# A change to a kernel

A Trainium2 kernel in Tile. Each change is traced through the code before it is run; then its result is given, and at the end why.

## The inputs

From the reference program:

~~~python
D_MODEL = 1024
BATCH = 1
SEQ = 1024
DEPTH = 2
DEC_BATCH = 1
DEC_SEQ = 64
PAST_LEN = 256
CHUNK = 64
Q_BLOCK = 128
H_G = 4
DV_G = D_MODEL // (2 * H_G)
DK_G = DV_G // 2
GATE_RANK = 16
GATE_NORMALIZER = 16.0
H_D = 4
DH_D = D_MODEL // (4 * H_D)
NUM_BUCKETS = 32
MAX_DISTANCE = 128
D_FF = 2816
CONV_W = 3
EPS = 1e-6
PROJ_SPLITS = (H_G * DK_G, H_G * DK_G, H_G * DV_G, H_G * DV_G, GATE_RANK,
               H_D * 2 * DH_D, H_D * 2 * DH_D, H_D * 2 * DH_D)
D_PROJ = sum(PROJ_SPLITS)
MIX_WIDTH = H_G * DV_G + H_D * 2 * DH_D
kernel_name = "hybrid_gla_diffattn_streaming_step"
_drawn_inputs = setup_inputs
def setup_inputs(seed: int = 0) -> dict:
    key = jax.random.key(seed)
    ks = jax.random.split(key, 24)
    nrm = lambda k, shape, s=1.0: jax.random.normal(k, shape, jnp.float32) * s
    F2 = 2 * D_FF
    return {
        "x_prompt": nrm(ks[0], (BATCH, SEQ, D_MODEL)),
        "x_sample": nrm(ks[1], (DEC_BATCH, DEC_SEQ, D_MODEL)),
        "cache_k": nrm(ks[2], (DEPTH, DEC_BATCH, H_D, PAST_LEN, 2 * DH_D)),
        "cache_v": nrm(ks[3], (DEPTH, DEC_BATCH, H_D, PAST_LEN, 2 * DH_D)),
        "state_gla": nrm(ks[4], (DEPTH, DEC_BATCH, H_G, DK_G, DV_G)),
        "state_conv": nrm(ks[5], (DEPTH, DEC_BATCH, CONV_W - 1, F2)),
        "t5_table": nrm(ks[6], (NUM_BUCKETS, H_D), 0.5),
        "w_in": nrm(ks[7], (DEPTH, D_MODEL, D_PROJ), D_MODEL ** -0.5),
        "w_gate_up": nrm(ks[8], (DEPTH, GATE_RANK, H_G * DK_G), GATE_RANK ** -0.5),
        "b_gate_up": nrm(ks[9], (DEPTH, H_G * DK_G), 0.1),
        "gla_norm": 1.0 + nrm(ks[10], (DEPTH, DV_G), 0.02),
        "lam_params": nrm(ks[11], (DEPTH, 4, DH_D), 0.1),
        "diff_norm": 1.0 + nrm(ks[12], (DEPTH, 2 * DH_D), 0.02),
        "w_out": nrm(ks[13], (DEPTH, MIX_WIDTH, D_MODEL), MIX_WIDTH ** -0.5),
        "ln_mix_pre": 1.0 + nrm(ks[14], (DEPTH, D_MODEL), 0.02),
        "ln_mix_post": 1.0 + nrm(ks[15], (DEPTH, D_MODEL), 0.02),
        "ln_ffn_pre": 1.0 + nrm(ks[16], (DEPTH, D_MODEL), 0.02),
        "ln_ffn_post": 1.0 + nrm(ks[17], (DEPTH, D_MODEL), 0.02),
        "w_ffn_up": nrm(ks[18], (DEPTH, D_MODEL, F2), D_MODEL ** -0.5),
        "conv_w": nrm(ks[19], (DEPTH, CONV_W, F2), CONV_W ** -0.5),
        "conv_b": nrm(ks[20], (DEPTH, F2), 0.01),
        "w_ffn_down": nrm(ks[21], (DEPTH, D_FF, D_MODEL), D_FF ** -0.5),
    }
def setup_inputs(seed=0):
    import zlib
    import numpy as np
    out = dict(_drawn_inputs(seed))
    spreads = {}
    factors = {'gla_norm': 3.712, 'diff_norm': 3.032, 'ln_ffn_post': 3.202, 'conv_b': 4.112}
    for name, (base, spread) in spreads.items():
        noise = np.random.default_rng([zlib.crc32(name.encode()), seed]).standard_normal(out[name].shape)
        drawn = base * np.exp(spread * noise) if base else spread * noise
        out[name] = __import__('jax').numpy.asarray(drawn.astype(out[name].dtype))
    for name, factor in factors.items():
        out[name] = (out[name] * factor).astype(out[name].dtype)
    return out
~~~

## The kernel

This version passes the check below. Parts that the changes do not touch are left out, as marked.

~~~python
import math
from collections import deque
from contextlib import ExitStack
import concourse.bass as bass
import concourse.tile as tile
from concourse import mybir
from concourse.masks import make_identity
from concourse._compat import with_exitstack
F32 = mybir.dt.float32
F32R = mybir.dt.float32r
U8 = mybir.dt.uint8
AF = mybir.ActivationFunctionType
ALU = mybir.AluOpType
AX = mybir.AxisListType
D = 1024
# ... lines 16 to 18 left out
T = SEQ + DEC
DEPTH = 2
# ... lines 21 to 37 left out
def hybrid_kernel(ctx: ExitStack, tc: tile.TileContext,
# ... lines 39 to 45 left out
    sb = ctx.enter_context(tc.tile_pool(name="sb", bufs=1))
# ... lines 47 to 49 left out
    XH = sb.tile([128, 8, T], F32R, name="XH")
    XL = sb.tile([128, 8, T], F32R, name="XL")
    MH = sb.tile([128, 4, T], F32R, name="MH")
    ML = sb.tile([128, 4, T], F32R, name="ML")
    WH = sb.tile([128, 4 * WSLOT], F32R, name="WH")
    WL = sb.tile([128, 4 * WSLOT], F32R, name="WL")
    RAW = sb.tile([128, 2 * WSLOT], F32, name="RAW")
    ACC = sb.tile([128, 8 * T], F32, name="ACC")
    IDR = sb.tile([128, 128], F32R, name="IDR")
    IDN = sb.tile([128, 128], F32, name="IDN")
    RB = sb.tile([128, T], F32, name="RB")
    SQ = sb.tile([128, T], F32, name="SQ")
    TMP = sb.tile([128, 3088], F32, name="TMP")
    OGT = sb.tile([128, 768], F32, name="OGT")
    MSK = sb.tile([128, 2, 128], U8, name="MSK")
    VC = sb.tile([128, DEPTH, 300], F32, name="VC")
    CO = sb.tile([128, 2, 2, 44], F32, name="CO")
    HALO = sb.tile([128, 4, 2], F32, name="HALO")
    ONE = sb.tile([128, 1], F32, name="ONE")
    NEGH = sb.tile([128, 4], F32, name="NEGH")
    RS = sb.tile([128, 9], F32, name="RS")
    SML = sb.tile([128, 64], F32, name="SML")
    LAM = sb.tile([128, DEPTH], F32, name="LAM")
    PS = pp.tile([128, 8, 512], F32, name="PS")
    XS = dr.tile([128, 8, T], F32, name="XS")
    QSd = dr.tile([4, 2, 128, T], F32, name="QSd")
    KSd = dr.tile([4, 2, 128, NK], F32, name="KSd")
    VSd = dr.tile([T, 512], F32, name="VSd")
    BNR = dr.tile([2, 129 * 766], F32, name="BNR")
# ... lines 79 to 85 stand in the diff
            n *= d
        clock["pe"] += max(0.107, n / 2400.0) if rhs.dtype == F32R else max(0.214, n / 600.0)
        nc.tensor.matmul(out, lhsT, rhs, **kw)
    def flip(out, in_, idn):
# ... lines 90 to 96 stand in the diff
    side = deque()
    ring = {"banks": (0, 1, 2), "i": 0}
    def bank():
        b = ring["banks"][ring["i"] % len(ring["banks"])]
        ring["i"] += 1
        return b
    def defer(fn):
        pend.append(fn)
        while len(pend) > 1:
            pend.pop(0)()
# ... lines 107 to 130 stand in the diff
        units.append((dma, slot))
        return len(units) - 1
    def fm_unit(w, c0, slot):
        return add_unit(lambda raw: nc.sync.dma_start(
            raw[:, :1024].rearrange("p (k c) -> p k c", k=8),
            w[:, c0:c0 + 128].rearrange("(k p) c -> p k c", p=128)), slot)
    def slab_units(w, c0, slot, extra=None):
        first = len(units)
        wd = 256 + (16 if extra is not None else 0)
        for half in range(2):
            def dma(raw, half=half):
                r = raw[:, :4 * wd].rearrange("p (k c) -> p k c", k=4)
                src = w[half * 512:half * 512 + 512].rearrange("(k p) c -> p k c", p=128)
                nc.sync.dma_start(r[:, :, :256], src[:, :, c0:c0 + 256])
                if extra is not None:
                    nc.sync.dma_start(r[:, :, 256:], src[:, :, extra:extra + 16])
            add_unit(dma, slot + half)
            units[-1] = (dma, slot + half, 4 * wd)
        return first
    def down_unit(w, r0, slot):
        return add_unit(lambda raw: nc.sync.dma_start(raw[:, :1024], w[r0:r0 + 128, :]), slot)
    def fetch(n):
        while st["dma"] <= min(n, len(units) - 1):
            u = st["dma"]
            units[u][0](RAW[:, (u % 2) * WSLOT:(u % 2 + 1) * WSLOT])
            st["dma"] += 1
# ... lines 157 to 161 left out
    def want(n):
        n = min(n, len(units) - 1)
        while st["prep"] <= n:
            u = st["prep"]
            fetch(u)
            w = units[u][2] if len(units[u]) > 2 else 1024
            src = RAW[:, (u % 2) * WSLOT:(u % 2) * WSLOT + w]
            hi, lo = wsl(0, u, 0, w), wsl(1, u, 0, w)
            act(hi, src, AF.Copy)
            V.tensor_tensor(lo, src, f(hi), ALU.subtract)
            st["prep"] += 1
            fetch(u + 1)
    def fm_block(u, g, rhs, evict, after=True):
        t0, n = GROUPS[g]
        b = bank()
# ... lines 177 to 182 left out
        defer(lambda: evict(b))
    def tt(t):
        return t * 128 if t < 8 else T - 128
    def tm_block(u, t, wd, evict):
        t0 = tt(t)
        b = bank()
        i = 0
        for X, w in ((XH, 0), (XL, 0), (XH, 1)):
# ... lines 191 to 194 left out
        defer(lambda: evict(b))
    def xrhs(k, hl, t0, n):
        return (XH, XL)[hl][:, k, t0:t0 + n]
# ... lines 198 to 213 left out
    def vec_cols(l, which):
        s = SQ[:, l * 512:(l + 1) * 512].rearrange("p (a c) -> p a c", a=4)
        for a in which:
# ... lines 217 to 225 left out
    def ln(l, i, k):
        return VC[:, l, 264 + i * 8 + k:265 + i * 8 + k]
# ... lines 228 to 233 left out
    for l in range(DEPTH):
        L = {}
# ... lines 236 to 256 left out
        for j in range(NF):
            order.append(("up", j))
            if j >= 2 and j % 2 == 0 and j <= 18:
                order.append(("dn", j - 2))
        order.append(("dn", 18))
        for kind, j in order:
            if kind == "up":
                L["up", j] = fm_unit(w_ffn_up[l], j * 128, nxt())
                fm_unit(w_ffn_up[l], FF + j * 128, nxt())
            else:
                for i in range(j, j + 2 if j < 18 else NF):
                    L["dn", i] = down_unit(w_ffn_down[l], i * 128, nxt())
        L["order"] = order
        lay.append(L)
    def ssum(g, b):
        for j in range(3):
            t0 = tt(3 * g + j)
            mm(PS[:, b, j:j + 1], SQ[:, t0:t0 + 128], ONE, start=True, stop=True)
    def rstd(g, b, dst):
        V.tensor_scalar(dst, PS[:, b, 0:3], 1.0 / D, EPS, ALU.mult, ALU.add)
        nc.gpsimd.tensor_tensor(dst, dst, NEGH[:, 0:3], ALU.pow)
    def bcast(g, b, src):
        for j in range(3):
            mm(PS[:, b, j * 128:(j + 1) * 128], src[:, j:j + 1].to_broadcast([128, 128]), IDN,
               start=True, stop=True)
        t0, n = GROUPS[g]
        if g < 2:
            act(RB[:, t0:t0 + n], PS[:, b, :n], AF.Copy)
        else:
            act(RB[:, t0:t0 + 256], PS[:, b, :256], AF.Copy)
            act(RB[:, SEQ:T], PS[:, b, 320:384], AF.Copy)
# ... lines 288 to 323 stand in the diff
                r0 = 64 if 3 * g + j == 8 else 0
                for hf in range(2):
                    b = 5 + hf
                    for q in range(4):
                        flip(PS[:, b, q * 128:(q + 1) * 128],
                                            accv[:, hf * 4 + q, tok:tok + 128], IDN)
                    i = (2 * j + hf) % 4
                    o = TMP[:, i * 512:(i + 1) * 512]
                    if hf:
                        V.tensor_copy(o, PS[:, b])
                    else:
                        act(o, PS[:, b], AF.Copy)
                    if r0:
                        nc.sync.dma_start(y_sample[0, :, hf * 512:(hf + 1) * 512], o[64:128])
                    else:
# ... lines 339 to 350 stand in the diff
    WROW = ACC[:, 7168:8192]
    def start_tile(t):
        r0 = 64 if t == 8 else 0
        stg = XST[r0:, t % 3]
        xs = XSC[r0:, t % 2]
        n, t0 = (64, SEQ) if t == 8 else (128, t * 128)
        nc.sync.dma_start(stg, x_sample[0] if t == 8 else x_prompt[0, t * 128:(t + 1) * 128])
        yield
        V.tensor_tensor(xs, stg, WROW[r0:], ALU.mult)
        act(psf[r0:, 6 * 512:8 * 512], stg, AF.Square, accum_out=RS[r0:, t:t + 1])
        def flip4(src, hf, b):
            pv = PS[:, b].rearrange("p (k t) -> p k t", k=4)[:, :, :n]
            for q in range(4):
                k = hf * 4 + q
                flip(pv[:, q], src[:, k * 128:(k + 1) * 128], IDN[r0:, r0:])
            return pv
        for hf in range(2):
            pv = flip4(xs, hf, 4 + hf)
            ks = slice(hf * 4, hf * 4 + 4)
            act(XH[:, ks, t0:t0 + n], pv, AF.Copy)
            V.tensor_tensor(XL[:, ks, t0:t0 + n], pv, f(XH[:, ks, t0:t0 + n]), ALU.subtract)
        r = RS[r0:, t:t + 1]
        V.tensor_scalar(r, r, 1.0 / D, EPS, ALU.mult, ALU.add)
        nc.gpsimd.tensor_tensor(r, r, NEGH[r0:, 0:1], ALU.pow)
        yield
        xt = XTT[:, t % 2].rearrange("p (k t) -> p k t", k=8)
        for hf in range(2):
            pv = flip4(stg, hf, 4 + hf)
            act(xt[:, hf * 4:hf * 4 + 4, :n], pv, AF.Copy)
        nc.sync.dma_start(XS[:, :, t0:t0 + n], xt[:, :, :n])
        yield
    def start_rb(g):
        bcast(g, 3, RS[:, 3 * g:3 * g + 3])
        yield
# ... lines 385 to 388 left out
    def bias_tables():
        for hp in range(2):
            br = SQ[:, 0:766].rearrange("p (h r) -> p h r", h=2)
            tv = TB.rearrange("p (b h) -> p h b", h=4)
            r = 0
            while r < 383:
                bk = t5_bucket(r - 255)
                e = r
                while e < 383 and t5_bucket(e - 255) == bk:
                    e += 1
                V.tensor_tensor(br[:, :, r:e], tv[:, 2 * hp:2 * hp + 2, 15:16].to_broadcast([128, 2, e - r]),
                                tv[:, 2 * hp:2 * hp + 2, bk:bk + 1].to_broadcast([128, 2, e - r]), ALU.subtract)
                r = e
            nc.sync.dma_start(BNR[hp, :128 * 766].rearrange("(p f) -> p f", f=766), SQ[:, 0:766])
            yield 5.0
            for hh in range(2):
                o = hh * 383 + 127
                nc.sync.dma_start(SQ[:, 512 * hh:512 * hh + 256],
                                  BNR[hp, o:o + 128 * 765].rearrange("(p f) -> p f", f=765)[:, :256])
            yield 4.0
            for hh in range(2):
                h = 2 * hp + hh
                bn = SQ[:, 512 * hh:512 * hh + 256]
                V.memset(bn[0:64, 192:256], BIG)
                sp = spill_buf()
                V.tensor_copy(sp[:, 0:256], bn)
                V.tensor_tensor(sp[:, 256:512], bn, f(sp[:, 0:256]), ALU.subtract)
                nc.sync.dma_start(BND[h], f(sp[:, 0:512]))
                yield 1.0
    def lam_cols():
        ORW = SQ[0:1, 386:514]
        V.memset(ORW, 1.0)
        for l in range(DEPTH):
            lam0 = 0.8 - 0.6 * math.exp(-0.3 * l)
            lp = SQ[0:1, 0:256]
            nc.sync.dma_start(lp, lam_params[l:l + 1].rearrange("a b c -> a (b c)"))
            yield 3.5
            pr = SQ[0:1, 256:384].rearrange("p (a c) -> p a c", a=2)
            lq = lp.rearrange("p (a b c) -> p a b c", a=2, b=2)
            V.tensor_tensor(pr, lq[:, :, 0], lq[:, :, 1], ALU.mult)
            e = SQ[0:1, 384:386]
            V.tensor_reduce(e, pr, AX.X, ALU.add)
            yield 1.0
            act(e, e, AF.Exp)
            yield 1.0
            V.tensor_tensor(e[:, 0:1], e[:, 1:2], e[:, 0:1], ALU.subtract)
            V.tensor_scalar(e[:, 0:1], e[:, 0:1], -lam0, None, ALU.add)
            yield 1.0
            mm(PS[:, 3, 0:1], ORW, e[:, 0:1], start=True, stop=True)
            V.tensor_copy(LAM[:, l:l + 1], PS[:, 3, 0:1])
            yield
    TB = sb.tile([128, 128], F32, name="TB")
    def consts():
        m = TMP[:, 0:128]
# ... lines 443 to 454 left out
    T32 = TMP[:, 0:768].rearrange("p (r c) -> p r c", r=2)
    KOUT = TMP[:, 768:1152]
    ASB = TMP[:, 1152:1664].rearrange("p (r h c) -> p r h c", r=2, h=2)
    VEV = TMP[:, 1664:2176].rearrange("p (r c) -> p r c", r=2)
    SPB = TMP[:, 1664:2432]
    OG = OGT.rearrange("p (r c) -> p r c", r=3)
    GDS = TMP[:, 3072:3088]
    WGU = TMP[0:16, 2720:2848]
    SQJ = TMP[:, 2848:2976]
    DECC = TMP[:, 2976:2993]
    GL = TMP[:, 2993:3010]
    def gate(l, p):
        nc.sync.dma_start(WGU, w_gate_up[l, :, p * 128:(p + 1) * 128])
        bg = VC[:, l, 296 + p:297 + p]
        for g in range(3):
            t0, n = GROUPS[g]
            b = 6 + g % 2
            mm(PS[:, b, :n], WGU, GDT[0:16, t0:t0 + n], start=True, stop=True)
            e = [x[:, t0:t0 + n] for x in E]
            act(e[0], PS[:, b, :n], AF.Abs, bias=bg)
            V.tensor_scalar(e[1], PS[:, b, :n], bg, 0.0, ALU.add, ALU.min)
            act(e[0], e[0], AF.Exp, scale=-1.0)
            yield 1.5
        act(E[0], E[0], AF.Ln, bias=1.0)
        yield 2.5
        V.tensor_tensor(E[2], E[1], E[0], ALU.subtract)
        e1, e2, e3 = [x.rearrange("p (c s) -> p c s", s=64) for x in E]
        for c in range(17):
            V.tensor_tensor_scan(e3[:, c], ONE.to_broadcast([128, 64]), e3[:, c], 0.0, ALU.mult, ALU.add)
            if c % 6 == 5:
                yield 1.8
        yield 1.5
        V.tensor_copy(GL, e3[:, :, 63])
        act(E[0], E[2], AF.Exp, scale=1.0 / 16)
        act(E[1], E[2], AF.Exp, scale=-1.0 / 16)
        yield 2.0
        V.tensor_copy(DECC, e1[:, :, 63])
        V.tensor_tensor(E[0], E[0], RB, ALU.mult)
        V.tensor_tensor(e3, GL[:, :, None].to_broadcast([128, 17, 64]), e3, ALU.subtract)
        yield 2.0
        act(E[2], E[2], AF.Exp, scale=1.0 / 16)
        V.tensor_tensor(E[1], E[1], RB, ALU.mult)
        yield 1.5
        V.tensor_tensor(E[2], E[2], RB, ALU.mult)
        done.add(("gate", l, p))
        yield 0.5
    def gla(l, p):
        V.memset(TMP[:, 1152:1664], 0.0)
# ... lines 503 to 512 left out
        def v0(t):
            b = bk(t, 0)
            V.copy_predicated(ASB[:, t % 2], MSK, PS[:, b:b + 2, 0:128])
            act(KE[:, t % 2], PS[:, 3, 0:128], AF.Copy)
# ... lines 517 to 523 left out
        def v1(t):
            if t == 8:
# ... lines 526 to 528 left out
                V.scalar_tensor_tensor(SR[:, 2], src, DECC[:, 16:17], PS[:, bk(t, 1), 128:256], ALU.mult, ALU.add)
                nc.sync.dma_start(gla_sample[l, 0, 2 * p:2 * p + 2].rearrange("h d v -> (h d) v"), SR[:, 2])
                return
            for c in range(2):
                ch = 2 * t + c
                sidx[t, c] = ch % 4
                V.scalar_tensor_tensor(SR[:, (ch + 1) % 4], SR[:, ch % 4], DECC[:, ch:ch + 1],
                                       PS[:, bk(t, c), 128:256], ALU.mult, ALU.add)
# ... lines 537 to 548 left out
        def v2(t):
            ms = SML[:, 8 + 2 * (t % 4):10 + 2 * (t % 4)]
            b = bk(t, 0)
            r = slice(0, 128) if t < 8 else slice(64, 128)
            for h in range(2):
                act(SQJ[r], PS[r, b + h, 256:384], AF.Square, accum_out=ms[r, h:h + 1])
            V.tensor_tensor(OG[r, t % 3].rearrange("p (h c) -> p h c", h=2), PS[r, b:b + 2, 256:384],
                            GR[r, t].rearrange("p (h c) -> p h c", h=2), ALU.mult)
        def v2b(t):
            r = slice(0, 128) if t < 8 else slice(64, 128)
            ms = SML[r, 8 + 2 * (t % 4):10 + 2 * (t % 4)]
            V.tensor_scalar(ms, ms, 1.0 / 128, EPS, ALU.mult, ALU.add)
            nc.gpsimd.tensor_tensor(ms, ms, NEGH[r, 0:2], ALU.pow)
        def v2c(t):
            r = slice(0, 128) if t < 8 else slice(64, 128)
            ms = SML[r, 8 + 2 * (t % 4):10 + 2 * (t % 4)]
            for h in range(2):
                o = OG[r, t % 3, h * 128:(h + 1) * 128]
                V.tensor_scalar(o, o, ms[:, h:h + 1], None, ALU.mult)
# ... lines 568 to 574 left out
        def v3(t):
# ... lines 576 to 579 left out
            act(hi, src, AF.Copy, scale=gn)
            V.scalar_tensor_tensor(ML[:, 2 * p:2 * p + 2, t0:t0 + n], src, gn, f(hi), ALU.mult, ALU.subtract)
        stages = ((v2c, 5), (v1, 2), (v0, 1), (v3, 6), (v2, 3), (v2b, 4), (s3, 5), (s2, 2), (s1, 1), (s0, 0))
        for i in range(9 + 6):
# ... lines 584 to 586 left out
            yield 3.0
    def ev_vg(l, p, t):
        def ev(b):
            act(GV[:, t], PS[:, b, 0:256], AF.Copy, scale=RS[:, t:t + 1])
            if p == 0:
                act(GDS, PS[:, b, 256:272], AF.Copy, scale=RS[:, t:t + 1])
# ... lines 593 to 595 left out
        r0, n, t0 = (0, 128, t * 128) if t < 8 else (64, 64, SEQ)
        flip(PS[0:16, b, 0:n], GDS[r0:], IDN[r0:, r0:])
        V.tensor_copy(GDT[0:16, t0:t0 + n], PS[0:16, b, 0:n])
    def ev_rg(t):
        def ev(b):
            act(GR[:, t], PS[:, b, 0:256], AF.Copy, scale=RS[:, t:t + 1])
        return ev
    def ev_kg(g):
        t0, n = GROUPS[g]
        def ev(b):
            for i in (1, 2):
                e = E[i][:, t0:t0 + n]
                V.tensor_tensor(e, PS[:, b, :n], e, ALU.mult)
        return ev
    def ev_qg(g):
        t0, n = GROUPS[g]
        def ev(b):
            e = E[0][:, t0:t0 + n]
            V.scalar_tensor_tensor(e, PS[:, b, :n], 0.125, e, ALU.mult, ALU.mult)
        return ev
    def split_out(src, n, pieces, buf=None):
        buf = spill_buf() if buf is None else buf.bitcast(F32R)
        sp = buf[:, 0:2 * n].rearrange("p (a c) -> p a c", a=2)
        act(sp[:, 0], src, AF.Copy)
# ... lines 620 to 625 left out
    def ev_qd(l, h, g):
        t0, n = GROUPS[g]
        def ev(b):
            x = next_t32(n)
            V.scalar_tensor_tensor(x, PS[:, b, :n], -0.125, RB[:, t0:t0 + n], ALU.mult, ALU.mult)
            split_out(x, n, [(0, n, QSd[h, :, :, t0:t0 + n])], SPB if h == 3 else None)
        return ev
    def ev_kd(l, h, g):
        t0, n = GROUPS[g]
        def ev(b):
            x = next_t32(n)
            V.tensor_tensor(x, PS[:, b, :n], RB[:, t0:t0 + n], ALU.mult)
            cols = [(0, n, t0)] if g < 2 else [(0, 256, t0), (256, 64, SEQ + PAST)]
            split_out(x, n, [(a, w, KSd[h, :, :, c:c + w]) for a, w, c in cols], SPB if h == 3 else None)
            def kout():
                b2 = bank()
# ... lines 642 to 644 left out
                if g < 2:
                    act(KOUT, PS[:, b2, 0:384], AF.Copy)
                    nc.sync.dma_start(k_prompt[l, 0, h, t0:t0 + 384].rearrange("(a p) c -> p a c", p=128),
                                      KOUT.rearrange("p (a c) -> p a c", a=3))
                else:
                    act(KOUT[:, 0:256], PS[:, b2, 0:256], AF.Copy)
                    act(KOUT[0:64, 256:384], PS[0:64, b2, 256:384], AF.Copy)
# ... lines 652 to 654 left out
            later.append(kout)
        return ev
    later = []
    def run_later():
        while later:
            later.pop(0)()
    def cache_prep(l):
        for h in range(4):
            c = TMP[:, 1664 + (h % 2) * 256:1920 + (h % 2) * 256].rearrange("p (a c) -> p a c", a=2)
            nc.sync.dma_start(c, cache_k[l, 0, h].rearrange("(a p) c -> p a c", p=128))
            yield 3.5
            for a in range(2):
                flip(PS[:, 7, a * 128:(a + 1) * 128], c[:, a], IDN)
            split_out(PS[:, 7, 0:256], 256, [(0, 256, KSd[h, :, :, SEQ:SEQ + PAST])])
    def ev_vd(l, s, t):
        def ev(b):
            x = VEV[:, t % 2]
            act(x, PS[:, b, 0:256], AF.Copy, scale=RS[:, t:t + 1])
# ... lines 673 to 680 left out
    xhf = XH.rearrange("p k t -> p (k t)")
# ... lines 682 to 704 left out
    AT = TMP[:, 0:2048].rearrange("p (r c) -> p r c", r=2)
    OD = TMP[:, 2048:2560].rearrange("p (r c) -> p r c", r=4)
    OSQ = TMP[:, 2560:2688]
# ... lines 708 to 713 left out
    def load_k(l, h, which, parts=(1, 0)):
        q, kh, kl, bn = stacks(l, h)
        for m, hl in which:
            for p in parts:
                c0, c1 = ((0, SEQ), (SEQ, NK))[p]
                for half in range(2):
                    nc.sync.dma_start(f((kh, kl)[hl][m][p][64 * half:64 * half + 64]),
# ... lines 721 to 730 left out
    def phase_b(l, head_hook):
        perm = (8, 0, 1, 2, 3, 4, 5, 6, 7)
        items = [(h, i) for h in range(4) for i in perm]
        half = []
        for h, i in items:
            small_k = i < 4 or i == 8
            half.append(sum(1 for x in half if x is not None) % 2 if small_k else None)
        def geom(j):
# ... lines 739 to 747 left out
            if far > n0:
                pieces.append((512, n0, far - n0, None))
            pieces.append((base + far, far, w, 256 - w))
            return 128, K, i * 128, base, pieces
        def sview(j, m):
            rows, K, q0, base, pieces = geom(j)
            o = m * 1024 + base + 512 * (half[j] or 0)
            return psf[:rows, o:o + K]
        def S(j, m):
# ... lines 757 to 760 left out
            for c0, k0, n, bc in pieces:
                c0 += m * 1024 + 512 * (half[j] or 0)
# ... lines 763 to 768 left out
        def small(j, a, n=1):
            o = 16 + (j % 6) * 8 + a
            return SML[:geom(j)[0], o:o + n]
        def MIN(j, m):
            V.tensor_reduce(small(j, m), sview(j, m), AX.X, ALU.min)
        def EXP(j, m):
            rows, K = geom(j)[:2]
            dst = (P0[:rows, j % 3, :K], P1[:rows, j % 2, :K])[m]
            act(dst, sview(j, m), AF.Exp, bias=small(j, m), scale=-1.0, accum_out=small(j, 2 + m))
        def C1(j):
            V.reciprocal(small(j, 4, 2), small(j, 2, 2))
        def C2(j):
            V.tensor_scalar(small(j, 6), small(j, 2), small(j, 5), LAM[:geom(j)[0], l:l + 1], ALU.mult, ALU.mult)
        def C3(j):
            rows, K = geom(j)[:2]
            p0 = P0[:rows, j % 3, :K]
            V.scalar_tensor_tensor(p0, P1[:rows, j % 2, :K], small(j, 6), p0, ALU.mult, ALU.add)
        def TR(j):
            rows, K = geom(j)[:2]
            for k0 in range(0, K, 128):
                w = min(128, K - k0)
                flip(PS[:w, 4 + (half[j] or k0 // 512), k0 % 512:k0 % 512 + rows], P0[:rows, j % 3, k0:k0 + w], IDN[:rows, :rows])
        def EV(j):
            rows, K = geom(j)[:2]
            for k0 in range(0, K, 512):
                n = min(512, K - k0)
                b = 4 + (half[j] or k0 // 512)
                if rows == 128:
                    act(AT[:, j % 2, k0:k0 + n], PS[:, b, :n], AF.Copy)
                else:
                    for kb in range(0, n, 128):
                        w = min(128, n - kb)
                        act(AT[:w, j % 2, k0 + kb:k0 + kb + rows], PS[:w, b, kb:kb + rows], AF.Copy)
# ... lines 802 to 811 left out
        def O1(j):
            rows = geom(j)[0]
            act(OD[:rows, j % 4], PS[:rows, 6 + j % 2, 0:128], AF.Copy, scale=small(j, 4))
        def O2(j):
            rows = geom(j)[0]
            act(OSQ[:rows], OD[:rows, j % 4], AF.Square, accum_out=small(j, 7))
        def O3(j):
            rows = geom(j)[0]
            o = OD[:rows, j % 4]
            ms = small(j, 7)
            nc.gpsimd.tensor_scalar(ms, ms, 1.0 / 128, EPS, ALU.mult, ALU.add)
            nc.gpsimd.tensor_tensor(ms, ms, NEGH[:rows, 0:1], ALU.pow)
            nc.gpsimd.tensor_scalar(o, o, ms, 1.0, ALU.mult, ALU.mult)
# ... lines 825 to 830 left out
        def OHH(j):
            h, q, src, dn = oh(j)
            act(XL[:, h, q], src, AF.Copy, scale=dn)
        def OHL(j):
            h, q, src, dn = oh(j)
            V.scalar_tensor_tensor(XL[:, 4 + h, q], src, dn, f(XL[:, h, q]), ALU.mult, ALU.subtract)
# ... lines 837 to 843 left out
        for s in range(N + max(lag for _, lag in order)):
# ... lines 845 to 850 left out
    EX = TMP[:, 0:772].rearrange("p (r c) -> p r c", r=2)
    def wo_rhs(k, hl, t0, n):
        if k < 4:
            return (MH, ML)[hl][:, k, t0:t0 + n]
        return XL[:, (k - 4) + 4 * hl, t0:t0 + n]
    def sq_flush():
        if st.get("sq"):
            sq, j = st.pop("sq")
            V.tensor_tensor(sq, sq, j, ALU.add)
    def sq_add(src, g, first):
        t0, n = GROUPS[g]
        sq = SQ[:, t0:t0 + n]
        if first:
            act(sq, src, AF.Square)
        else:
            st["sqi"] = st.get("sqi", 0) + 1
            j = EX[:, st["sqi"] % 2, :n]
            act(j, src, AF.Square)
        sq_flush()
        if not first:
            st["sq"] = (sq, j)
    def ev_wo(m, g, first, last):
        t0, n = GROUPS[g]
        def ev(b):
            act(accv[:, m, t0:t0 + n], PS[:, b, :n], AF.Copy)
            sq_add(PS[:, b, :n], g, first)
            if last:
                sq_flush()
        return ev
    CV = TMP[:, 772:2316].rearrange("p (r c) -> p r c", r=4)
    fl = {"q": [], "n": 0}
    def ffn_step(l, new):
# ... lines 883 to 887 left out
        del q[3:]
        if new is not None:
# ... lines 890 to 899 left out
            if g < 2:
                V.tensor_tensor(e[:, 2:2 + n], PS[:, b, :n], RB[:, t0:t0 + n], ALU.mult)
                V.tensor_copy(hal, e[:, n:n + 2])
                w = n
            else:
                V.tensor_tensor(e[:, 2:258], PS[:, b, :256], RB[:, t0:t0 + 256], ALU.mult)
                V.tensor_copy(e[:, 258:260], VC[:, l, 176 + u:176 + u + 45:44])
                V.tensor_tensor(e[:, 260:324], PS[:, b, 256:320], RB[:, SEQ:T], ALU.mult)
# ... lines 908 to 911 left out
            act(c, e[:, 0:w], AF.Identity, bias=cb(l, u), scale=cw(l, 0, u))
            new.update(e=e, c=c, w=w, u=u, t0=t0, n=n)
        if len(q) > 1 and q[1] is not None:
            p = q[1]
            e, c, w, u = p["e"], p["c"], p["w"], p["u"]
            V.scalar_tensor_tensor(c, e[:, 1:1 + w], cw(l, 1, u), c, ALU.mult, ALU.add)
            V.scalar_tensor_tensor(c, e[:, 2:2 + w], cw(l, 2, u), c, ALU.mult, ALU.add)
            if p["s"] == 0:
                act(c, c, AF.Gelu_apprx_tanh)
            else:
                o = q[2]
                y, n, g = o["c"], p["n"], p["g"]
                if g < 2:
                    V.tensor_tensor(y[:, :n], y[:, :n], c, ALU.mult)
                else:
                    V.tensor_tensor(y[:, :256], y[:, :256], c[:, :256], ALU.mult)
                    V.tensor_tensor(y[:, 256:320], y[:, 258:322], c[:, 258:322], ALU.mult)
                act(MH[:, p["j"] % 4, p["t0"]:p["t0"] + n], y[:, :n], AF.Copy)
                p["y"] = y
    def ev_dn(first, last, m, g):
        t0, n = GROUPS[g]
        def ev(b):
            a = accv[:, m, t0:t0 + n]
            if first:
                act(a, PS[:, b, :n], AF.Copy)
            else:
                V.tensor_tensor(a, PS[:, b, :n], a, ALU.add)
            if last:
                sq_add(a, g, m == 0)
                if m == 7:
                    sq_flush()
        return ev
    def dn_mms(b, j0, fs, m, g, first, last):
        t0, n = GROUPS[g]
        tot = len(fs) * 3
        i = 0
        for jj in fs:
            for w, hl in ((0, 0), (0, 1), (1, 0)):
                mm(PS[:, b, :n], wsl(w, L["dn", jj], m * 128, 128), (MH, ML)[hl][:, jj % 4, t0:t0 + n],
                   start=first and i == 0, stop=last and i == tot - 1)
                i += 1
    def conv_out(l):
        for s, dst in ((0, conv_prompt), (1, conv_sample)):
            for r in range(2):
                flip(PS[0:44, 6, r * 128:(r + 1) * 128], CO[:, s, r], IDN)
            o = TMP[0:44, 772 + s * 256:1028 + s * 256]
            V.tensor_copy(o, PS[0:44, 6, 0:256])
            nc.sync.dma_start(dst[l, 0].rearrange("r (a p) -> a r p", p=128),
                              o.rearrange("a (r p) -> a r p", r=2))
        yield
    V.memset(RS, 1.0)
    starts = [start_tile(t) for t in range(9)]
    def x_step(*ts):
        for t in ts:
            next(starts[t])
# ... lines 967 to 976 left out
    want(0)
    x_step(1)
    want(1)
    x_step(2)
    for _ in start_rb(0):
# ... lines 982 to 984 left out
    def vec_setup():
        for l in range(DEPTH):
            vec_cols(l, (0, 1, 2, 3))
            lam0 = 0.8 - 0.6 * math.exp(-0.3 * l)
            V.tensor_scalar(VC[:, l, 299:300], VC[:, l, 299:300], 1.0 - lam0, None, ALU.mult)
        consts()
    for l in range(DEPTH):
        L = lay[l]
        ring["banks"] = (0, 1, 2)
        tag = ("D", l - 1)
        def kq_block(kind, h, g):
            if l:
                need((tag, "x", g))
            e = {"kd": ev_kd, "qd": ev_qd}[kind](l, h, g)
            def ev(b):
                if l:
                    need((tag, "rs", g))
                e(b)
            fm_block(L[kind, h], g, xrhs, ev)
            run_later()
        first = L["kd", 0]
        for g in range(3):
            if l == 0 and g:
                for _ in start_rb(g):
                    pass
            for i in range(6):
                kq_block(("kd", "qd")[i % 2], i // 2, g)
                if l == 0:
                    x_step(*start_plan.get((g, i), ()))
                if g == 0:
# ... lines 1015 to 1024 stand in the diff
        flush()
        run_later()
        drain()
        for t in range(9):
            tm_block(L["vg0"], t, 272, ev_vg(l, 0, t))
            if t:
# ... lines 1031 to 1037 stand in the diff
                gd_t(8)
            if t in (2, 6):
                want(L["kg0"] + (t > 2))
            pump()
        flush()
        need(("gate", l, 0))
        act(GR, GR, AF.Silu)
        for kind, ev in (("kg0", ev_kg), ("qg0", ev_qg)):
            for g in range(3):
                fm_block(L[kind], g, xrhs, ev(g))
                if g == 0:
                    want(L[kind] + 2)
                pump()
        flush()
# ... lines 1052 to 1058 stand in the diff
                want(L["vg1"] + (t > 2))
# ... lines 1060 to 1066 stand in the diff
                want(L["rg1"] + (t > 2))
            pump()
        for t in range(9):
            tm_block(L["rg1"], t, 256, ev_rg(t))
            if t in (2, 6):
                want(L["kg1"] + (t > 2))
            pump()
        flush()
        need(("gate", l, 1))
        act(GR, GR, AF.Silu)
        for kind, ev in (("kg1", ev_kg), ("qg1", ev_qg)):
            for g in range(3):
                fm_block(L[kind], g, xrhs, ev(g))
                if g == 0:
                    want(L[kind] + 2)
# ... lines 1082 to 1088 stand in the diff
                want(L["kd", 3] + (t > 2))
            pump()
        load_q(l, 0)
        load_k(l, 0, ((0, 0),))
        load_k(l, 0, ((0, 1),), (1,))
        for kind in ("kd", "qd"):
            for g in range(3):
                kq_block(kind, 3, g)
                if kind == "qd" and g == 0:
                    load_k(l, 0, ((0, 1), (1, 0)), (0,))
                if kind == "qd" and g == 1:
                    drain()
                    load_v(l, 0)
                pump()
        flush()
        run_later()
        load_k(l, 0, ((1, 0), (1, 1)), (1,))
        load_k(l, 0, ((1, 1),), (0,))
        load_q(l, 1)
        load_k(l, 1, ((0, 0), (0, 1), (1, 0), (1, 1)))
        load_v(l, 1)
        wo = [u for _, u in L["wo"]]
        fetch(wo[1])
        def hook(h):
            if h < 2:
                load_head(l, h + 2)
            elif h == 2:
                want(wo[1])
        phase_b(l, hook)
        ring["banks"] = (0, 1, 2, 3, 4, 7)
        tag = ("C", l)
        for g in range(3):
            residual(g)
        plan = [(0, i, i + 2 if i < 6 else 0) for i in range(8)]
        plan += [(1, i, i + 3 if i > 4 else 0) for i in range(4, 8)]
        plan += [(1, i, 11 if i == 8 else 0) for i in range(8, 12)]
        plan += [(2, i, i + 3 if i > 8 else 0) for i in range(8, 12)]
        plan += [(2, i, i + 3 if i > 12 else 15) for i in range(12, 16)]
        for n, (g, i, w) in enumerate(plan):
            m, u = L["wo"][i]
            if w:
                want(wo[0] + w)
            fm_block(u, g, wo_rhs, ev_wo(m, g, n % 8 == 0, n % 8 == 7))
# ... lines 1132 to 1138 stand in the diff
                need((tag, "rs", g))
                ffn_step(l, {"b": b, "j": j, "s": s, "g": g})
            fm_block(L["up", j] + s, g, xrhs, ev)
        for g in range(3):
            for j in range(2):
                for s in range(2):
                    up_block(j, s, g)
                    if g == 0 and j == 0:
                        want(L["up", 1] + s)
                    pump()
        drain()
        want(L["up", 1] + 3)
        for kind, j in L["order"][2:]:
            n = L[kind, j]
            if kind == "up":
                for g in range(3):
                    for s in range(2):
                        up_block(j, s, g)
                        if g in (0, 1) and s:
                            want(n + 2 + g)
            elif j < 18:
                for m in range(8):
                    for g in range(3):
                        b = bank()
                        dn_mms(b, j, (j, j + 1), m, g, True, True)
                        defer(lambda m=m, g=g, b=b, j=j: ev_dn(j == 0, False, m, g)(b))
                    if m in (1, 4):
                        want(n + 2 + (m > 1))
            else:
                for g in range(3):
                    residual(g)
                flush()
                ffn_step(l, None)
# ... lines 1172 to 1193 stand in the diff
_OUTS = [((1, 1024, 1024), 'float32'), ((1, 64, 1024), 'float32'),
         ((2, 1, 4, 1024, 128), 'float32'), ((2, 1, 4, 1024, 128), 'float32'),
         ((2, 1, 4, 64, 128), 'float32'), ((2, 1, 2, 5632), 'float32'),
         ((2, 1, 4, 64, 128), 'float32'), ((2, 1, 4, 64, 128), 'float32'),
         ((2, 1, 4, 64, 128), 'float32'), ((2, 1, 2, 5632), 'float32')]
def kernel(**inputs):
    import numpy as _np
    import concourse.bacc as _bacc
    import concourse.tile as _tile
    from concourse import mybir as _mybir
    from concourse.bass_utils import run_bass_kernel_spmd as _run
    nc = _bacc.Bacc("TRN2", target_bir_lowering=False, num_devices=1)
    arrays, args = {}, []
    for name in _INS:
        a = _np.ascontiguousarray(inputs[name])
        arrays[f"in_{name}_dram"] = a
        args.append(nc.dram_tensor(f"in_{name}_dram", a.shape, _mybir.dt.from_np(a.dtype), kind="ExternalInput").ap())
    for i, (shape, dtype) in enumerate(_OUTS):
        dt = _mybir.dt.from_np(_np.dtype(dtype))
        args.append(nc.dram_tensor(f"out_{i}_dram", shape, dt, kind="ExternalOutput").ap())
    with _tile.TileContext(nc) as tc:
        hybrid_kernel(tc, *args)
    r = _run(nc, [arrays], core_ids=[0])
    return tuple(r.results[0][f"out_{i}_dram"] for i in range(len(_OUTS)))
~~~

## The check

Each version is built for the chip and then run in the instruction-level simulator with its race detector on. The run must end, and the outputs must be finite and agree with the reference within bounds. A version can fail by a data race, a semaphore race, a deadlock, NaN or inf, wrong values, a read of memory that it has not written, or a refusal by the build. The simulator fills memory that was never written with NaN and refuses most reads of bytes that still belong to an earlier tile. Tile gives a tile its slot at its first write; tiles of one tag take their slots in the order in which the code first writes them, while other ready work may be reordered; a deadlock over slots is found when the kernel is built.

## Change 1, to the kernel above

~~~diff
--- before.py
+++ after.py
@@ -79,7 +79,7 @@
     BND = dr.tile([4, 128, 512], F32, name="BND")
     accv = ACC.rearrange("p (k t) -> p k t", k=8)
     psf = PS.rearrange("p b n -> p (b n)")
-    clock = {"pe": 0.0, "side": 0.0}
+    clock = {"pe": 0.0, "dve": 0.0}
     def mm(out, lhsT, rhs, **kw):
         n = 1
         for d in rhs.shape[1:]:
@@ -90,7 +90,17 @@
         clock["pe"] += 0.109
         nc.tensor.transpose(out, in_, idn)
     act = nc.scalar.activation
-    V = nc.vector
+    class Vector:
+        def __getattr__(self, name):
+            op = getattr(nc.vector, name)
+            def run(out, *a, **kw):
+                n = 1
+                for d in (a[0] if name == "tensor_reduce" else out).shape[1:]:
+                    n *= d
+                clock["dve"] = max(clock["dve"], clock["pe"] - 2.0) + 0.07 + n / 960.0
+                return op(out, *a, **kw)
+            return run
+    V = Vector()
     def f(ap):
         return ap.bitcast(F32)
     pend = []
@@ -107,24 +117,28 @@
     def flush():
         while pend:
             pend.pop(0)()
-    def pump(n=1, force=False):
-        for _ in range(n):
-            if not side or (clock["pe"] < clock["side"] and not force):
-                return
-            while side:
-                try:
-                    clock["side"] = clock["pe"] + (next(side[0]) or 0.0)
-                    break
-                except StopIteration:
-                    side.popleft()
+    front = deque()
+    def step(q, i=0):
+        try:
+            q[i][1] = clock["pe"] + (next(q[i][0]) or 0.0)
+        except StopIteration:
+            del q[i]
+    def pump(n=1, ahead=1.5):
+        while front and clock["pe"] >= front[0][1]:
+            step(front)
+        while n and side and clock["pe"] >= side[0][1] and clock["dve"] < clock["pe"] + ahead:
+            step(side)
+            n -= 1
+    def beside(gen, first=False):
+        (front if first else side).append([gen, 0.0])
     done = set()
     def need(key):
         while key not in done:
-            assert side, key
-            pump(force=True)
+            assert front or side, key
+            step(front or side)
     def drain():
-        while side:
-            pump(force=True)
+        while front or side:
+            step(front or side)
     units = []
     st = {"dma": 0, "prep": 0, "t32": 0, "spill": 0}
     def add_unit(dma, slot):
@@ -288,36 +302,45 @@
     def residual(g):
         t0, n = GROUPS[g]
         nc.sync.dma_start(f(XH[:, :, t0:t0 + n]), XS[:, :, t0:t0 + n])
-    def chain(l, g, which, last, tag, slow):
+    def acc_norm(g):
+        c = SML[:, 3 * (g % 2):3 * (g % 2) + 3]
+        ssum(g, 5)
+        rstd(g, 5, c)
+        yield 1.6
+        bcast(g, 6, c)
+        done.add(("acc", g))
+        yield
+    def chain(l, g, which, last, tag):
         t0, n = GROUPS[g]
         sqb = TMP[:, 2316:3084].rearrange("p (r t) -> p r t", r=2)
         nl, nw = (l, 2) if which == 1 else (l + 1, 0)
         rb = RB[:, t0:t0 + n]
         sq = SQ[:, t0:t0 + n]
-        ssum(g, 5)
-        rstd(g, 5, SML[:, 0:3])
-        yield 1.6
-        bcast(g, 6, SML)
+        while ("acc", g) not in done:
+            yield 0.5
+        done.remove(("acc", g))
+        def a(k):
+            return accv[:, k, t0:t0 + n]
         def tail(k):
-            V.scalar_tensor_tensor(XL[:, k, t0:t0 + n], accv[:, k, t0:t0 + n], ln(nl, nw, k),
+            V.scalar_tensor_tensor(XL[:, k, t0:t0 + n], a(k), ln(nl, nw, k),
                                    f(XH[:, k, t0:t0 + n]), ALU.mult, ALU.subtract)
             if k:
                 V.tensor_tensor(sq, sq, sqb[:, k % 2, :n], ALU.add)
+        V.tensor_tensor(a(0), a(0), rb, ALU.mult)
         for k in range(8):
-            a = accv[:, k, t0:t0 + n]
-            V.tensor_tensor(a, a, rb, ALU.mult)
-            V.scalar_tensor_tensor(a, a, ln(l, which, k), f(XH[:, k, t0:t0 + n]), ALU.mult, ALU.add)
+            if k < 7:
+                V.tensor_tensor(a(k + 1), a(k + 1), rb, ALU.mult)
+            V.scalar_tensor_tensor(a(k), a(k), ln(l, which, k), f(XH[:, k, t0:t0 + n]), ALU.mult, ALU.add)
             if not last:
-                act(XH[:, k, t0:t0 + n], a, AF.Copy, scale=ln(nl, nw, k))
-                act(sqb[:, k % 2, :n] if k else sq, a, AF.Square)
+                act(XH[:, k, t0:t0 + n], a(k), AF.Copy, scale=ln(nl, nw, k))
+                act(sqb[:, k % 2, :n] if k else sq, a(k), AF.Square)
                 if k:
                     tail(k - 1)
-            if k % 2:
-                if k == 7 and not last:
+                if k == 7:
                     tail(7)
                     nc.sync.dma_start(XS[:, :, t0:t0 + n], accv[:, :, t0:t0 + n])
                     done.add((tag, "x", g))
-                yield (2.2 if last else 4.2) * slow + (0.8 if k == 1 else 0.0)
+            yield
         if last:
             for j in range(3):
                 tok = tt(3 * g + j)
@@ -339,12 +362,14 @@
                         nc.sync.dma_start(y_prompt[0, tok:tok + 128, hf * 512:(hf + 1) * 512], o)
                 yield
             return
-        ssum(g, 5)
-        rstd(g, 5, RS[:, 3 * g:3 * g + 3])
-        yield 1.6
-        bcast(g, 6, RS[:, 3 * g:3 * g + 3])
-        done.add((tag, "rs", g))
-        yield
+        def x_norm():
+            ssum(g, 5)
+            rstd(g, 5, RS[:, 3 * g:3 * g + 3])
+            yield 1.6
+            bcast(g, 6, RS[:, 3 * g:3 * g + 3])
+            done.add((tag, "rs", g))
+            yield
+        front.append([x_norm(), clock["pe"] + 1.5])
     XST = ACC[:, 0:3072].rearrange("p (r c) -> p r c", r=3)
     XSC = ACC[:, 3072:5120].rearrange("p (r c) -> p r c", r=2)
     XTT = ACC[:, 5120:7168].rearrange("p (r c) -> p r c", r=2)
@@ -1015,10 +1040,10 @@
                     want(first + min(i + 2, 5))
                     if l == 0 and i == 5:
                         vec_setup()
-                        side.append(bias_tables())
-                        side.append(lam_cols())
+                        beside(bias_tables())
+                        beside(lam_cols())
                 if l == 0 and g == 0 and i == 5 or l and g == 2 and i == 0:
-                    side.append(cache_prep(l))
+                    beside(cache_prep(l))
                 if g == 2 and i in (1, 3):
                     want(first + 6 + (i > 1))
                 pump(1 + (l > 0))
@@ -1031,7 +1056,7 @@
                 gd_t(t - 1)
             if t in (1, 5):
                 want(L["rg0"] + (t > 2))
-        side.append(gate(l, 0))
+        beside(gate(l, 0))
         for t in range(9):
             tm_block(L["rg0"], t, 256, ev_rg(t))
             if t == 0:
@@ -1052,7 +1077,7 @@
         drain()
         def vd_block(s, t):
             tm_block(L["vd%d" % s], t, 256, ev_vd(l, s, t))
-        side.append(gla(l, 0))
+        beside(gla(l, 0))
         for t in range(9):
             vd_block(0, t)
             if t in (2, 6):
@@ -1060,7 +1085,7 @@
             pump()
         flush()
         drain()
-        side.append(gate(l, 1))
+        beside(gate(l, 1))
         for t in range(9):
             tm_block(L["vg1"], t, 256, ev_vg(l, 1, t))
             if t in (2, 6):
@@ -1082,7 +1107,7 @@
                 pump()
         flush()
         drain()
-        side.append(gla(l, 1))
+        beside(gla(l, 1))
         for t in range(9):
             vd_block(1, t)
             if t in (2, 6):
@@ -1132,7 +1157,8 @@
             pump()
             if n % 8 == 7:
                 flush()
-                side.append(chain(l, g, 1, False, tag, 1.2))
+                front.append([acc_norm(g), clock["pe"] + 1.0])
+                beside(chain(l, g, 1, False, tag))
         def up_block(j, s, g):
             need((tag, "x", g))
             def ev(b):
@@ -1172,22 +1198,27 @@
                 ffn_step(l, None)
                 want(n + 2)
                 want(n + 3)
-                side.append(conv_out(l))
+                beside(conv_out(l))
                 for g in range(3):
-                    for half in range(2):
-                        ms = range(4 * half, 4 * half + 4)
-                        bs = {m: bank() for m in ms}
-                        for m in ms:
-                            dn_mms(bs[m], j, (18, 19), m, g, True, False)
-                        if g == 2 and half:
+                    ahead = range(4) if g == 0 else ()
+                    bs = {m: bank() for m in ahead}
+                    for m in ahead:
+                        dn_mms(bs[m], j, (18, 19), m, g, True, False)
+                        pump()
+                    for m in range(8):
+                        if m in bs:
+                            b = bs[m]
+                            dn_mms(b, j, (20, 21), m, g, False, True)
+                        else:
+                            b = bank()
+                            dn_mms(b, j, (18, 19, 20, 21), m, g, True, True)
+                        if g == 2 and m == 6:
                             want(n + 4)
-                        for m in ms:
-                            dn_mms(bs[m], j, (20, 21), m, g, False, True)
-                            defer(lambda m=m, g=g, b=bs[m]: ev_dn(False, True, m, g)(b))
-                            if m % 2:
-                                pump()
+                        defer(lambda m=m, g=g, b=b: ev_dn(False, True, m, g)(b))
+                        pump()
                     flush()
-                    side.append(chain(l, g, 3, l == DEPTH - 1, ("D", l), (1.8, 1.4, 1.3)[g]))
+                    front.append([acc_norm(g), clock["pe"] + 1.0])
+                    beside(chain(l, g, 3, l == DEPTH - 1, ("D", l)))
                 want(n + 5)
     drain()
 _INS = ['x_prompt', 'x_sample', 'cache_k', 'cache_v', 'state_gla', 'state_conv', 't5_table', 'w_in', 'w_gate_up', 'b_gate_up', 'gla_norm', 'lam_params', 'diff_norm', 'w_out', 'ln_mix_pre', 'ln_mix_post', 'ln_ffn_pre', 'ln_ffn_post', 'w_ffn_up', 'conv_w', 'conv_b', 'w_ffn_down']
~~~

### Trace

1. Hunks in order.
- `clock`: "side" becomes "dve", host-side Python only.
- `V` becomes a wrapper over `nc.vector` that adds to `clock["dve"]`.
- `pump`, `need` and `drain` now serve two deques, `front` and `side`, whose entries are `[gen, time]`.
- `chain` loses its first `ssum`/`rstd`/`bcast` to the new `acc_norm(g)` (SML 0:6, PSUM banks 5 and 6, RB). It yields per k, runs one RB multiply ahead, and pushes `x_norm` on `front`.
- `side.append(...)` becomes `beside(...)` in eight places, and after the output projection both `acc_norm` and `chain` are queued.
- The last down projection: two half passes over m become one pass over m, with a four-bank head start only for g == 0. `want(n + 4)` moves to `g == 2 and m == 6`.

2. Wrapper. `run(out, *a, **kw)` takes the shape from `out`, or from `a[0]` for `tensor_reduce`. `V.tensor_reduce(e, pr, AX.X, ALU.add)` gives `pr.shape`, and `V.memset(RS, 1.0)` gives the tile's shape. The printed calls pass the output positionally, and the wrapper forwards their arguments unchanged. It emits the same instruction.

3. Host scheduler. Can `need` or `drain` spin forever? `chain` loops on `while ("acc", g) not in done: yield 0.5`, but its `acc_norm(g)` is appended to `front` just before it. `step(front or side)` serves `front` first, so in a forced step the key is present before `chain` is reached. In `pump`, `n` falls with each side step, so that loop ends too. When `chain` appends `x_norm` and then ends, `step(side)` catches StopIteration and deletes `side[0]`; `front` is a different deque. `need((tag, "rs", g))` then finds `x_norm` there. No endless loop arises.

4. Can `acc_norm(1)` spoil values of group 0? Its columns are `SML[:, 3:6]` against `0:3`. `acc_norm(2)` reuses `0:3`, but `front` runs only its head, so `acc_norm(0)` has finished its `bcast` first. GLA uses SML from 8 and phase B from 16 (`16 + (j % 6) * 8 + a`). No overlap. RB slices are per group, and `x_norm(g)` overwrites `rb` only after all eight multiplies of that chain were emitted.

5. Banks 5 and 6. `ssum` writes `PS[:, 5, 0:3]` and `rstd` reads it before the yield; `bcast` writes bank 6 and copies it out in one step. `conv_out` flips into bank 6 and copies it out in one step. No value in banks 5 or 6 lives across a yield. The ring in this phase is `(0, 1, 2, 3, 4, 7)`, so open accumulations never share those banks.

6. The multiply ahead in `chain`. `a(0)` is multiplied before the loop, and trip k multiplies `a(k + 1)` for k < 7. Trip 0 handles a(1), trip 3 a(4), trip 6 a(7), and trip 7 none. Every slice is scaled exactly once before its `scalar_tensor_tensor`.

7. Down pass banks, g = 0. `ahead` takes four ring banks for m 0..3 with `first=True, last=False`. The second call has `first=False`, so `start` is False, and `stop` comes at its end. m = 4 takes a fifth bank, m = 5 a sixth, and m = 6 the first one again. By then `defer`, which holds one back, has emitted m = 0's eviction. The accumulation is sound.

8. Down pass weights. Here `n = L["dn", 18]`, and the layout adds `down_unit` for i in 18..21 consecutively, so units n..n+3 are down rows 18, 19, 20, 21. Each fills 1024 columns. `want(n + 2)` and `want(n + 3)` run before the g loop. All four are read for every (g, m), so they must hold four distinct slots. The storage is `WH = sb.tile([128, 4 * WSLOT], ...)` and the same for `WL`.

9. Could there be room for a fifth unit? `nxt`, `wsl` and the value of WSLOT are left out, so bound WSLOT by space. A slab half uses `4 * wd` = 4·272 = 1088 columns, so WSLOT is at least 1088. With T = 1088: XH, XL and ACC take 3·34816 = 104448 bytes, MH and ML 34816, RB and SQ 8704, TMP 12352, OGT 3072, VC 2400. That is already 165792 bytes per partition. WH, WL and RAW add 10·WSLOT·4. At 1088 this is 43520, giving 209312 before the small tiles, against the about 208 KiB (212992 bytes) that the Trainium skill's SBUF page calls usable on trn2. WSLOT therefore cannot hold two units: four slots exist and all four are live.

10. Unit n + 4 for l = 0 is the first unit of layer 1. Whichever slot `nxt` gave it, that slot holds one of rows 18..21. Before the change, `want(n + 4)` stood at `g == 2 and half`, after the `(18, 19)` matmuls of m 4..7 had been emitted for the last group. Rows 18 and 19 were then dead, so a slot of theirs was free; only 20 and 21 were still to be read.

11. After the change, trips at g = 2: m = 5 runs `dn_mms(b, j, (18, 19, 20, 21), ...)`. m = 6 runs the same, then `want(n + 4)`. Earlier wants reached only n + 3, so `st["prep"]` is n + 4 and the body runs: `act(hi, src, AF.Copy)` and `V.tensor_tensor(lo, src, f(hi), ...)` overwrite 1024 or more columns of a live slot. Then m = 7 runs `dn_mms(b, j, (18, 19, 20, 21), 7, 2, True, True)`, reading columns 896..1023 of each slot.

12. Is that a race? Tile orders conflicting accesses in the order the code emits them. The refill waits for m = 6's reads, and m = 7's matmuls wait for the refill. They read layer 1's projection weights in place of one down row block, with finite data. No build check concerns it.

13. Size. `accv[:, 7, 704...]`-style group 2 columns, features 896..1023, lose one of 22 row blocks and gain 128 products with weights of scale 1/32 instead of about 1/53. That is an error of tens of percent in those features. It passes through the RMS norm and the enlarged `ln_ffn_post` into the residual, then into layer 1's keys, values and `y_sample`. For l = 1, `min(n, len(units) - 1)` makes the call a no-op, so only layer 0 is hurt.

14. Correction to step 13: the group's exact first token comes from `GROUPS`, which is not printed. `tt(3 * g + j)` places tiles 6..8 there, so it starts at token 768.

15. Another place: the final chain writes `TMP[:, 0:2048]` while `sq_add` may hold a pending square in `EX = TMP[:, 0:772]`. Whether a pump falls between them depends on the clocks, so it is only possible, and it too would give finite wrong values.

16. Ranking: the early `want(n + 4)` is met on every schedule, in layer 0's last down block. The clock-dependent EX overlap comes second. Scheduler, banks and norms close. The forecast is a run that ends with finite outputs whose layer-1 values disagree with the reference.

Verdict before the run: it gives wrong values (chance of passing: 4 in 100).

### Result

The version produced NaN or inf.

~~~text
NonfiniteError: SML_86 has 128 nan elements, 0.78125%
~~~

## Trying a fix

Step 15's overlap: signed outputs added to `SQ` can give `rstd` a negative pow base, hence NaN. In `bcast`, 128 of 16384 elements is one `SML` partition broadcast over 128 columns; `_86` is a tile suffix. `o` must leave `EX`; step 11's separate refill moves past m = 7.

~~~diff
--- before.py
+++ after.py
@@ -352,5 +352,5 @@
                                             accv[:, hf * 4 + q, tok:tok + 128], IDN)
                     i = (2 * j + hf) % 4
-                    o = TMP[:, i * 512:(i + 1) * 512]
+                    o = TMP[:, 772 + i * 512:772 + (i + 1) * 512]
                     if hf:
                         V.tensor_copy(o, PS[:, b])
@@ -1213,5 +1213,5 @@
                             b = bank()
                             dn_mms(b, j, (18, 19, 20, 21), m, g, True, True)
-                        if g == 2 and m == 6:
+                        if g == 2 and m == 7:
                             want(n + 4)
                         defer(lambda m=m, g=g, b=b: ev_dn(False, True, m, g)(b))
~~~

The four output buffers now take `TMP` columns 772 to 2819, past `EX` and inside 3088. `CV` is finished by `ffn_step(l, None)`, the last chain never writes `sqb`, and `conv_out` copies and sends its rows in one step. The refill follows the final read of all four down rows. No space is added. Left-out buffers are the remaining risk, along with a numerical mismatch that the NaN hid. Chance of passing: 86 in 100.

The patched version passed the check.

The pass confirms that the two hunks together suffice; neither ran alone, the negative sum was not printed, and no chip ran it. Moving `o` cures the overlap: the last chain cannot replace a square awaiting `sq_flush` in `EX`. Nothing is silenced and no order is added there. The refill gives up its head start over m = 7's matmuls. That `CV` is finished rests partly on left-out lines of `ffn_step`.

## Why change 1 failed

The deciding rule comes from the code: a scratch buffer may not be rewritten, by a step that `pump()` runs or by any other, before the read that still needs its value has been emitted. Tile keeps the emitted order of such conflicting accesses, and that order is wrong. The starting kernel has the same `o`; likely its timed yields kept it out of that window. Likewise a weight slot may be refilled only after its last reader is emitted. A chip would execute the same order and be harmed.

The trace in hindsight. Step 15 found the pair, "the final chain writes `TMP[:, 0:2048]` while `sq_add` may hold a pending square", but closed with "it too would give finite wrong values". It did not follow the signed sum into the power in `rstd`. It also left the clocks untraced, although `chain` now yields None and is paced by `clock["dve"]`, with a `pump()` after every m.

Step 16 therefore ranked the overlap second. Its "norms close" missed the clobbered sum that `acc_norm` reads, and its forecast of "a run that ends with finite outputs" was false: the NaN arose in that norm, and here it stopped the run, when `bcast` read it, before any final comparison of values.

Steps 9 to 13 name the early `want(n + 4)`. By the printed sizes it does overwrite a live weight slot before m = 7 in layer 0, but finite weights cannot make a true sum of squares negative. The patched version moves that call to m = 7; its effect alone is not run. Step 1 counts eight places where `side.append` becomes `beside`; with the two `chain` calls the diff has ten, which decides nothing here.

To carry over. When a change re-paces interleaved generators, list every scratch range still awaiting a deferred read at each point where a generator may step (`pump`, `need` or `drain`), and compare it with what the generators write there. Then follow a clobbered sum of squares into its power, where a negative value becomes NaN.
